# A change to a kernel

A Trainium2 kernel in Tile. Each change is traced through the code before it is run; then its result is given, and at the end why.

## The inputs

From the reference program:

~~~python
D_MODEL = 1024
BATCH = 1
SEQ = 128
DEPTH = 1
DEC_BATCH = 1
DEC_SEQ = 512
PAST_LEN = 128
GRID_W = 64
N_HEADS = 16
N_KV_HEADS = 4
HEAD_DIM = 64
ATT_WIDTH = N_HEADS * HEAD_DIM
KV_WIDTH = N_KV_HEADS * HEAD_DIM
CONV_WIDTH = D_MODEL
CONV_K = 3
D_FF = 2816
Q_BLOCK = 128
ROPE_THETA = 10000.0
AXIS_DIM = HEAD_DIM // 2
N_ADA = 6
EPS = 1e-6
IN_SPLITS = (ATT_WIDTH, KV_WIDTH, KV_WIDTH, CONV_WIDTH, CONV_WIDTH, CONV_WIDTH, D_MODEL, D_MODEL)
IN_WIDTH = 3 * CONV_WIDTH + ATT_WIDTH + 2 * KV_WIDTH + 2 * D_MODEL
kernel_name = "hybrid_diffusion_prefix_gqa_shortconv_step"
_drawn_inputs = setup_inputs
def setup_inputs(seed: int = 0) -> dict:
    key = jax.random.key(seed)
    ks = jax.random.split(key, 24)
    f32 = jnp.float32
    nrm = lambda k, shape, s: (jax.random.normal(k, shape, f32) * s)
    gain = lambda k, shape: 1.0 + 0.05 * jax.random.normal(k, shape, f32)
    return {
        "x_prompt": nrm(ks[0], (BATCH, SEQ, D_MODEL), 1.0),
        "x_sample": nrm(ks[1], (DEC_BATCH, DEC_SEQ, D_MODEL), 1.0),
        "cache_k": nrm(ks[2], (DEC_BATCH, DEPTH, PAST_LEN, N_KV_HEADS, HEAD_DIM), 1.0),
        "cache_v": nrm(ks[3], (DEC_BATCH, DEPTH, PAST_LEN, N_KV_HEADS, HEAD_DIM), 1.0),
        "c": nrm(ks[4], (DEC_BATCH, D_MODEL), 1.0),
        "c_ctx": nrm(ks[5], (D_MODEL,), 1.0),
        "w_ada": nrm(ks[6], (DEPTH, D_MODEL, N_ADA * D_MODEL), 0.5 * D_MODEL ** -0.5),
        "b_ada": nrm(ks[7], (DEPTH, N_ADA * D_MODEL), 0.01),
        "g_pre1": gain(ks[8], (DEPTH, D_MODEL)),
        "g_post1": gain(ks[9], (DEPTH, D_MODEL)),
        "g_pre2": gain(ks[10], (DEPTH, D_MODEL)),
        "g_post2": gain(ks[11], (DEPTH, D_MODEL)),
        "w_in": nrm(ks[12], (DEPTH, D_MODEL, IN_WIDTH), D_MODEL ** -0.5),
        "q_norm": gain(ks[13], (DEPTH, HEAD_DIM)),
        "k_norm": gain(ks[14], (DEPTH, HEAD_DIM)),
        "w_att_out": nrm(ks[15], (DEPTH, ATT_WIDTH, D_MODEL), ATT_WIDTH ** -0.5),
        "conv_w": nrm(ks[16], (DEPTH, CONV_K, CONV_WIDTH), CONV_K ** -0.5),
        "w_conv_out": nrm(ks[17], (DEPTH, CONV_WIDTH, D_MODEL), CONV_WIDTH ** -0.5),
        "w_o": nrm(ks[18], (DEPTH, D_MODEL, D_MODEL), D_MODEL ** -0.5),
        "w_up": nrm(ks[19], (DEPTH, D_MODEL, 2 * D_FF), D_MODEL ** -0.5),
        "conv_ffn": nrm(ks[20], (DEPTH, CONV_K, 2 * D_FF), CONV_K ** -0.5),
        "w_down": nrm(ks[21], (DEPTH, D_FF, D_MODEL), D_FF ** -0.5),
    }
def setup_inputs(seed=0):
    import zlib
    import numpy as np
    out = dict(_drawn_inputs(seed))
    spreads = {}
    factors = {'cache_k': 8.0,
     'cache_v': 8.0,
     'b_ada': 3.529,
     'g_post1': 3.463,
     'g_pre2': 2.903,
     'g_post2': 3.943,
     'q_norm': 8.0}
    for name, (base, spread) in spreads.items():
        noise = np.random.default_rng([zlib.crc32(name.encode()), seed]).standard_normal(out[name].shape)
        drawn = base * np.exp(spread * noise) if base else spread * noise
        out[name] = __import__('jax').numpy.asarray(drawn.astype(out[name].dtype))
    for name, factor in factors.items():
        out[name] = (out[name] * factor).astype(out[name].dtype)
    return out
~~~

## The kernel

This version passes the check below. Parts that the changes do not touch are left out, as marked.

~~~python
import math
from contextlib import ExitStack
import numpy as np
import concourse.bass as bass
import concourse.tile as tile
from concourse import mybir
from concourse.masks import make_identity
from concourse._compat import with_exitstack
F32 = mybir.dt.float32
F32R = mybir.dt.float32r
AF = mybir.ActivationFunctionType
ALU = mybir.AluOpType
# ... lines 13 to 16 left out
NTOK = 640
# ... lines 18 to 20 left out
NKV = 4
# ... lines 22 to 24 left out
HALF = NCOL // 2
# ... lines 26 to 53 left out
def trunk_layer(ctx, tc, x_prompt, x_sample, cache_k, cache_v, c, c_ctx, w_ada, b_ada, g_pre1, g_post1, g_pre2,
# ... lines 55 to 57 left out
    V, S, G, PE = nc.vector, nc.scalar, nc.gpsimd, nc.tensor
# ... lines 59 to 67 left out
    const = ctx.enter_context(tc.tile_pool(name="const", bufs=1))
    wp = ctx.enter_context(tc.tile_pool(name="wp", bufs=3))
    ra = ctx.enter_context(tc.tile_pool(name="ra", bufs=1))
    dp = ctx.enter_context(tc.tile_pool(name="dp", bufs=1, space=bass.MemoryType.DRAM))
    early = ExitStack()
    ps = early.enter_context(tc.tile_pool(name="ps", bufs=3, space=bass.MemoryType.PSUM))
# ... lines 74 to 76 left out
    def nm(s):
        cnt[0] += 1
        return f"{s}_{cnt[0]}"
    def region(pool, tag, shape, dtype, name):
        return pool.tile([128] + shape, dtype, tag=tag, name=name)
    def ps2():
        return ps.tile([128, 1024], F32, tag="s2", name=nm("s2"), bufs=3)
    def ps1():
        return psa.tile([128, 512], F32, tag="s1", name=nm("s1"), bufs=2)
# ... lines 86 to 90 left out
    def raw_tile():
        return wp.tile([128, 1024], F32, tag="raw", name=nm("raw"), bufs=3)
    class Unit:
        def __init__(self, parts, n):
            self.parts, self.n = parts, n
        def at(self, k, c0=0, cols=None):
            a = k * self.n + c0
            return tuple(x[:, a:a + (self.n if cols is None else cols)] for x in self.parts)
    def split(raw, eng):
        n = raw.shape[1]
        hi = wp.tile([128, 1024], F32R, tag="whi", name=nm("whi"), bufs=3)
        lo = wp.tile([128, 1024], F32R, tag="wlo", name=nm("wlo"), bufs=3)
        S.activation(hi[:, :n], raw, AF.Copy)
        eng.tensor_tensor(out=lo[:, :n], in0=raw, in1=hi[:, :n].bitcast(F32), op=ALU.subtract)
        return hi, lo
    def fetch(i):
        while len(state["raw"]) < min(i, len(units), state["limit"]):
# ... lines 108 to 111 left out
            state["raw"].append(raw)
    def cut_upto(m, eng=V):
        while len(state["cut"]) < min(m, len(units), state["limit"]):
            w, k0, nk, c0, n = units[len(state["cut"])]
            raw = state["raw"][len(state["cut"])]
            state["cut"].append(Unit(split(raw[:, :nk * n], eng), n))
    def next_unit(eng=V):
        i = state["next"]
        state["next"] += 1
        fetch(i + 3)
        cut_upto(i + 2, eng)
        return state["cut"][i]
    def mm3(out, ah, al, bh, bl, start, stop):
        PE.matmul(out, ah, bh, start=start, stop=False)
        PE.matmul(out, ah, bl, start=False, stop=False)
        PE.matmul(out, al, bh, start=False, stop=stop)
    def gemm_block(out, unit, xh, xl, blk):
        b0, b1 = BLKS[blk]
        for k in range(KT):
            wh, wl = unit.at(k)
            mm3(out[:, OFF + b0:OFF + b1], wh, wl, xh[:, k, b0:b1], xl[:, k, b0:b1], k == 0, k == KT - 1)
    def gemm(xh, xl):
        unit, out = next_unit(), ps2()
        for blk in range(2):
            gemm_block(out, unit, xh, xl, blk)
        return out[:, OFF:OFF + NTOK]
    ident = const.tile([128, 128], F32, name="ident")
    make_identity(nc, ident)
    sel = const.tile([128, 32], F32, name="sel")
    V.reduce_sum(sel, ident.rearrange("p (j c) -> p c j", c=32), axis=AX.X)
    mhalf = const.tile([128, 8], F32, name="mhalf")
    G.memset(mhalf, -0.5)
    s32 = const.tile([128, 32 * KT + 30], F32, name="s32")
    G.memset(s32, 0.0)
    svec = s32[:, 0:32 * KT].rearrange("p (k c) -> p k c", c=32)
    feat = const.tile([128, 120], F32, name="feat")
    F_B, F_PRE1, F_POST1, F_PRE2, F_POST2, F_CONV = 16, 64, 72, 80, 88, 96
# ... lines 149 to 154 stand in the diff
    UL = region(ra, "r1", [KT, NTOK], F32R, "UL")
    def rstd_of(ssq, n, inv, pool):
        var = pool.tile([128, n], F32, tag=f"var{n}", name=nm("var"), bufs=NT)
        r = pool.tile([128, n], F32, tag=f"rstd{n}", name=nm("rstd"), bufs=NT)
        G.tensor_scalar(out=var, in0=ssq, scalar1=inv, scalar2=EPS, op0=ALU.mult, op1=ALU.add)
        G.tensor_tensor(out=r, in0=var, in1=mhalf[:, :n], op=ALU.pow)
        return r
    def ada_load(raw, c0):
        nc.sync.dma_start(raw.rearrange("p (k c) -> p k c", c=128), w_ada[:, c0:c0 + 128].rearrange("(k p) c -> p k c", p=128))
    def ada_mm(out, raw, row=0, start=True, stop=True):
        for k in range(KT):
            j = 32 * (k % 4)
            PE.matmul(out[j:j + 32, :], s32[:, 32 * k + 30 - row:32 * k + 62 - row], raw[:, k * 128:(k + 1) * 128], start=start and k < 4,
                      stop=stop and k >= 4, tile_position=(0, j))
    ada_raw = {}
    def ada2_load(i):
        ada_raw[i] = raw_tile()
        ada_load(ada_raw[i], (2, 4, 3, 5)[i // KT] * D + (i % KT) * 128)
    def ada2_mm(i, p=None):
        p = (ps1() if p is None else p)[:, 0:128]
        for n in range(2):
            ada_mm(p, ada_raw[2 * i + n], 2 * ((2 * i + n) % 16), n == 0, n == 1)
        return p
    def ada2_keep(i, p, acc):
        a = acc[:, i // KT * 128:i // KT * 128 + 128]
        if i % KT == 0:
            V.tensor_copy(a, p)
        else:
            V.tensor_tensor(out=a, in0=a, in1=p, op=ALU.add)
    def ada2_fold(acc):
        p = ps1()
        for i in range(2):
            PE.matmul(p[:, 32 * i:32 * i + 32], acc[:, i * 128:(i + 1) * 128], sel, start=True, stop=True)
# ... lines 188 to 195 left out
    def mod_rows(i0, n, pool, pt):
        m = n * 2 * KT
        PE.transpose(pt[0:m, 0:128], mod[:, i0:i0 + n].rearrange("p i r f -> p (i r f)"), ident)
        mrow = pool.tile([64, 128], F32, tag="mrow", name=nm("mrow"), bufs=1)
        V.tensor_copy(mrow[0:m, :], pt[0:m, 0:128])
# ... lines 201 to 205 left out
    kvp_ = atts.enter_context(tc.tile_pool(name="kv", bufs=1))
    fixed = ctx.enter_context(ExitStack())
    fixed.enter_context(tc.manual_schedule(engines={mybir.EngineType.PE, mybir.EngineType.Activation, mybir.EngineType.DVE}))
    with tc.tile_pool(name="pro", bufs=2) as pro, tc.manual_schedule(engines={mybir.EngineType.SP}):
# ... lines 210 to 212 left out
        for _ in range(WARM):
            PE.transpose(wps[:, 0:128], ident, ident)
        def load_rows(srcs, eng):
            rows = pro.tile([72, 128], F32, tag="rows", name=nm("rows"), bufs=2)
            n = 0
            for src in srcs:
                m = src.shape[0] * src.shape[1] // 128
                eng.dma_start(rows[n:n + m, :], src.rearrange("o (k p) -> (o k) p", p=128))
                n += m
            return rows[0:n, :]
# ... lines 223 to 225 left out
        def araw_tile():
            return pro.tile([128, 1024], F32, tag="araw", name=nm("araw"), bufs=4)
# ... lines 228 to 237 left out
        ada_loads(0, [araw_tile() for _ in range(2)])
        fetch(1)
        ada_loads(1, [araw_tile() for _ in range(2)])
        fetch(3)
        def features():
            ptr = ps1()
            PE.transpose(ptr[:, 0:72], rows1, ident[0:72, 0:72])
# ... lines 245 to 254 left out
        def square(t):
            junk = pro.tile([128, D], F32, tag="junk", name=nm("junk"), bufs=1)
            ssq = pro.tile([128, 1], F32, tag="ssq", name=nm("ssq"), bufs=NT)
            S.activation(junk, XT[:, t, :], AF.Square, accum_out=ssq)
            rs[t] = rstd_of(ssq, 1, 1.0 / D, pro)
        def normal(t):
            xns[t] = pro.tile([128, D], F32, tag="xn", name=nm("xn"), bufs=XB)
            V.tensor_scalar(out=xns[t], in0=XT[:, t, :], scalar1=rs[t], scalar2=None, op0=ALU.mult)
        def x_turn(t):
            p = xps[t] = ps2()
            for k in range(KT):
                PE.transpose(p[:, k * 128:(k + 1) * 128], xns[t][:, k * 128:(k + 1) * 128], ident)
        def x_copy(t, hf):
            src = xps[t].rearrange("p (k c) -> p k c", c=128)[:, 4 * hf:4 * hf + 4]
            dst = xT[:, 4 * hf:4 * hf + 4, t * 128:(t + 1) * 128]
            if t > 0 and hf == 0:
                S.activation(dst, src, AF.Copy)
            else:
                V.tensor_copy(dst, src)
        def ada1_mm(g, i):
# ... lines 275 to 278 left out
            for k in range(KT):
                j, raw, m = 32 * (k % 4), araws[g][i * n + k * n // KT], k % (KT // n) * 128 * n
                PE.matmul(out[j:j + 32, :], s32[:, 32 * k + 30:32 * k + 62], raw[:, m:m + 128 * n], start=k < 4, stop=k >= 4,
                          tile_position=(0, j))
        def ada1_copy(g):
            n = len(GROUPS[g])
            es[g] = pro.tile([128, 512], F32, tag="e", name=nm("e"))
            S.activation(es[g][:, 0:256 * n], pas[g][:, 0:256 * n], AF.Copy)
        def ada1_fold(g):
            n, pa = len(GROUPS[g]), pas[g]
            for i in range(2 * n):
                PE.matmul(pa[:, 2 * i:2 * i + 2], es[g][:, i * 128:(i + 1) * 128], sel[:, 0:2], start=True, stop=True)
# ... lines 291 to 295 left out
        def modulate(f):
            u = pro.tile([128, NTOK], F32, tag="u", name=nm("u"))
# ... lines 298 to 300 left out
            S.activation(UH[:, f, :], u, AF.Copy)
            V.tensor_tensor(out=UL[:, f, :], in0=u, in1=UH[:, f, :].bitcast(F32), op=ALU.subtract)
        def kv_mm(f, ts):
            for t in ts:
                sl = slice(t * 128, (t + 1) * 128)
                mm3(kvp[t], UH[:, f, sl], UL[:, f, sl], *state["cut"][f].at(0), f == 0, f == KT - 1)
# ... lines 307 to 310 left out
        VV = kvp_.tile([128, 6, 256], F32, name="VV")
        def k_turn(t, kd, p):
            for h in range(4):
                PE.transpose(p[:, h * 128:(h + 1) * 128], kd[:, h].rearrange("p s d -> p (s d)"), ident)
        def k_done(t, p):
# ... lines 316 to 318 left out
            S.activation(kh, p, AF.Copy)
            V.tensor_tensor(out=kl, in0=p, in1=kh.bitcast(F32), op=ALU.subtract)
# ... lines 321 to 352 left out
        kv01, kv23, kv4a = ps2(), ps2(), ps2()
# ... lines 354 to 362 left out
        for f in range(KT):
# ... lines 364 to 370 left out
            if f == 2:
                nc.sync.dma_start(VV[:, 0, :], cache_v.rearrange("t h d -> t (h d)"))
# ... lines 373 to 385 left out
            if f == 0:
                ada_loads(3, [XT[:, 4, :]] + [araw_tile() for _ in range(3)])
            kv_mm(f, (0, 1))
            if f + 1 < KT:
                g = {0: 1, 1: 2, 3: 3, 5: 4, 6: 5}.get(f)
                if g:
                    ada1_fold(g)
                modulate(f + 1)
            else:
                cut_upto(10)
            kv_mm(f, (2, 3, 4))
            if f == KT - 3:
                V.tensor_scalar(out=gains[0], in0=gains[0], scalar1=HD ** -0.5, scalar2=None, op0=ALU.mult)
                for i in range(2):
                    for a in range(2):
                        V.tensor_tensor(out=tabs[i][:, :, 0, a * 32:a * 32 + 32], in0=rt[:, :, 0, a * 32:a * 32 + 32],
                                        in1=gains[i][:, :, a * 32:a * 32 + 32].broadcast_to((128, 4, 32)), op=ALU.mult)
                        for hf in range(2):
                            d0, s0 = a * 32 + hf * 16, a * 32 + (1 - hf) * 16
                            V.tensor_tensor(out=tabs[i][:, :, 1, d0:d0 + 16], in0=rt[:, :, 1, d0:d0 + 16],
                                            in1=gains[i][:, :, s0:s0 + 16].broadcast_to((128, 4, 16)), op=ALU.mult)
            if f == KT - 2:
                cut_upto(9)
                p = ps1()
                k_turn(5, ck, p)
                k_done(5, p)
                ptr = ps1()
                PE.transpose(ptr[:, 0:48], rows2, ident[0:48, 0:48])
                V.tensor_copy(feat[:, 72:120], ptr[:, 0:48])
                V.tensor_scalar(out=feat[:, F_POST1:F_POST2 + KT], in0=feat[:, F_POST1:F_POST2 + KT], scalar1=D ** 0.5, scalar2=None,
                                op0=ALU.mult)
# ... lines 417 to 422 stand in the diff
        def rotate(pz, t, i, out, tm, eng=G):
            z = pz.rearrange("p (h d) -> p h d", d=HD)
            if t == 0:
                V.tensor_tensor(out=out, in0=z, in1=gains[i].broadcast_to((128, 4, HD)), op=ALU.mult)
                return
            z5, t5 = z.rearrange("p h (a s e) -> p h a s e", a=2, s=2), tm.rearrange("p h (a s e) -> p h a s e", a=2, s=2)
            sn = tabs[i][:, t - 1, 1, :].rearrange("p (a s e) -> p a s e", a=2, s=2)
            for hf in range(2):
                V.tensor_tensor(out=t5[:, :, :, hf, :], in0=z5[:, :, :, 1 - hf, :],
                                in1=sn[:, :, hf, :].unsqueeze(1).broadcast_to((128, 4, 2, 16)), op=ALU.mult)
            V.tensor_tensor(out=out, in0=z, in1=tabs[i][:, t - 1:t, 0, :].broadcast_to((128, 4, HD)), op=ALU.mult)
            eng.tensor_tensor(out=out, in0=out, in1=tm, op=ALU.add)
        def squares(pz):
            sq = at.tile([128, 4, HD], F32, tag="z", name=nm("sq"), bufs=ZB)
            S.activation(sq, pz.rearrange("p (h d) -> p h d", d=HD), AF.Square)
            return sq
        def factors(sq, rstd):
            ssq = at.tile([128, 4], F32, tag="ssq", name=nm("ssq"), bufs=NT)
            V.reduce_sum(ssq, sq, axis=AX.X)
            G.tensor_scalar(out=ssq, in0=ssq, scalar1=1.0 / HD, scalar2=EPS, op0=ALU.mult, op1=ALU.add)
            G.tensor_tensor(out=rstd, in0=ssq, in1=mhalf[:, :4], op=ALU.pow)
        QH, QL, rq, qfs = {}, {}, {}, {}
        def q_begin(g):
            rq[g] = at.tile([128, NT, 4], F32, tag="rq", name=nm("rq"), bufs=2)
            QH[g], QL[g] = (at.tile([128, 2, NTOK], F32R, tag=x, name=nm(x), bufs=2) for x in ("QH", "QL"))
        def q_part(pz, g, t, ks):
            sl = slice(t * 128, (t + 1) * 128)
            for k in ks:
                mm3(pz, UH[:, k, sl], UL[:, k, sl], *state["cut"][KT + 2 * g + k // 4].at(k % 4), k == 0, k == KT - 1)
        def q_rotate(pz, g, t, eng=G):
            tm = at.tile([128, 4, HD], F32, tag="z", name=nm("zt"), bufs=ZB)
            qf = qfs[g, t] = at.tile([128, 4, HD], F32, tag="qf", name=nm("qf"), bufs=2)
            rotate(pz, t, 0, qf, tm, eng)
        def q_turn(g, t, p=None):
            p = ps1() if p is None else p
            for i in range(2):
                PE.transpose(p[:, i * 128:(i + 1) * 128], qfs[g, t][:, 2 * i:2 * i + 2].rearrange("p h d -> p (h d)"), ident)
            src = p[:, 0:256].rearrange("p (i c) -> p i c", i=2)
            qh, ql = (x[g][:, :, t * 128:(t + 1) * 128] for x in (QH, QL))
            S.activation(qh, src, AF.Copy)
            def low():
                V.tensor_tensor(out=ql, in0=src, in1=qh.bitcast(F32), op=ALU.subtract)
            return low
        def q_turn_both(g):
            p = ps2()
            for t in range(2):
                for i in range(2):
                    PE.transpose(p[:, 512 * t + i * 128:512 * t + (i + 1) * 128], qfs[g, t][:, 2 * i:2 * i + 2].rearrange("p h d -> p (h d)"),
# ... lines 471 to 473 left out
            def parts():
                S.activation(qh, src, AF.Copy)
                V.tensor_tensor(out=ql, in0=src, in1=qh.bitcast(F32), op=ALU.subtract)
            return parts
        def scores(outs, g, pi, qs, kh, kl, ks):
            for n, (kk, q) in enumerate(((kh, QH[g]), (kl, QH[g]), (kh, QL[g]))):
                for h in range(2):
                    rows = slice(64 * h, 64 * h + 64)
                    PE.matmul(outs[h], q[rows, pi, qs], kk[rows, g, ks], start=n == 0, stop=n == 2, tile_position=(64 * h, 0))
# ... lines 483 to 506 left out
            ring_used(2)
            return lambda: ada2_keep(i, p, acc)
        ring_load(3)
        warm = at.tile([128, 1], F32, name="warm", bufs=1)
        S.activation(warm, mhalf[:, 0:1], AF.Exp)
        kds, kfs, rks, sqs, pzs = {}, {}, {}, {}, {}
        def k_rotate(t):
            if t in (0, 2):
                room = wide([128, 2, NKV, HD], "room")
                kf, tm = room[:, 0], room[:, 1]
                kds[t] = wide([128, NKV, 2, HD], "room")
            else:
                room = at.tile([128, 5, 256], F32, tag="PT", name=nm("room"), bufs=3)
                kf, tm = (room[:, i, :].rearrange("p (h d) -> p h d", d=HD) for i in range(2))
                kds[t] = room[:, 2:4, :].rearrange("p a (b s d) -> p (a b) s d", s=2, d=HD)
            kfs[t] = kf
            rks[t] = at.tile([128, 4], F32, tag="rk", name=nm("rk"), bufs=NT)
            rotate(kvp[t][:, 0:256], t, 1, kf, tm, V if t in (1, 3) else G)
        def k_copies(t):
            sqs[t] = squares(kvp[t][:, 0:256])
            S.activation(VV[:, 5 if t == 0 else t, :], kvp[t][:, 256:512], AF.Copy)
        def k_factors(t):
            factors(sqs.pop(t), rks[t])
        def k_double(t):
            if t == 1:
                for i in range(2):
                    G.tensor_tensor(out=kds[t][:, :, i, :], in0=kfs[t], in1=rks[t].unsqueeze(2).broadcast_to((128, NKV, HD)), op=ALU.mult)
                return
# ... lines 535 to 540 stand in the diff
            p = ps2()[:, 0:512]
            k_turn(t, kds[t], p)
            k_done(t, p)
        def q_first(t):
            pzs[t] = ps1()[:, 0:256]
            q_part(pzs[t], 0, t, range(KT))
        def q_rotate_first(t):
            q_rotate(pzs[t], 0, t, V)
            sqs["q", t] = squares(pzs[t])
        def q_factors(t):
            factors(sqs.pop(("q", t)), rq[0][:, t, :])
        PT = {}
        def small(tag, n=1, bufs=4):
            return at.tile([128, n], F32, tag=tag, name=nm(tag), bufs=bufs)
        def cut_hi(i):
            raw = state["raw"][i]
            hi, lo = (wp.tile([128, 1024], F32R, tag=x, name=nm(x), bufs=3) for x in ("whi", "wlo"))
            S.activation(hi, raw, AF.Copy)
            def low(a=0, b=1024):
                V.tensor_tensor(out=lo[:, a:b], in0=raw[:, a:b], in1=hi[:, a:b].bitcast(F32), op=ALU.subtract)
                if b == 1024:
                    ring_used(1)
            state["cut"].append(Unit((hi, lo), units[i][4]))
            return low
        class Step:
            def __init__(self, g, place=None):
                self.g, self.place = g, place
                self.ctx = place is None
                self.pr = {}
                if self.ctx:
                    p = ps2().rearrange("p (h i c) -> p h i c", h=2, c=128)
                    for i in range(2):
                        scores([p[:, h, i, :] for h in range(2)], g, i, slice(0, 128), KCH, KCL, slice(0, 128))
                    self.sc = p[:, :, 0:2, :].rearrange("p h i c -> p i h c")
                else:
                    qh, pi, qi = place
                    q0 = NCTX + qh * 256 + qi * 128
                    both = [ps2(), ps2()]
                    for b0, b1 in BLKS:
                        scores([x[:, OFF + b0:OFF + b1] for x in both], g, pi, slice(q0, q0 + 128), KH, KL, slice(b0, b1))
                    self.sc = [x[:, OFF:OFF + NTOK] for x in both]
            def most(self, h):
                if self.ctx:
                    self.mx = small("mxc", 4, 1)
                    V.tensor_reduce(out=self.mx.rearrange("p (i h) -> p i h", h=2), in_=self.sc, axis=AX.X, op=ALU.max, negate=True)
                    V.tensor_tensor(out=self.mx, in0=self.mx, in1=rq[self.g][:, 0, :], op=ALU.mult)
                    return
                qh, pi, qi = self.place
                mx = small("mx")
                V.tensor_reduce(out=mx, in_=self.sc[h], axis=AX.X, op=ALU.max, negate=True)
                rs = rq[self.g][:, 1 + 2 * qh + qi, 2 * pi + h:2 * pi + h + 1]
                V.tensor_tensor(out=mx, in0=mx, in1=rs, op=ALU.mult)
                self.pr[h] = (mx, rs)
            def exps(self, h):
                if self.ctx:
                    pr, self.sm = at.tile([128, 4, 128], F32, tag="pr", name=nm("pr"), bufs=4), small("smc", 4, 1)
                    for i in range(4):
                        S.activation(pr[:, i, :], self.sc[:, i // 2, i % 2, :], AF.Exp, bias=self.mx[:, i:i + 1],
                                     scale=rq[self.g][:, 0, i:i + 1], accum_out=self.sm[:, i:i + 1])
                    self.pr = pr
                    return
                mx, rs = self.pr[h]
                pr, sm = wide([128, NTOK]), small("sm")
                S.activation(pr, self.sc[h], AF.Exp, bias=mx, scale=rs, accum_out=sm)
                self.pr[h] = (pr, sm)
            def shares(self, h):
                if self.ctx:
                    V.reciprocal(self.sm, self.sm)
                    G.tensor_tensor(out=self.pr, in0=self.pr, in1=self.sm.unsqueeze(2).broadcast_to((128, 4, 128)), op=ALU.mult)
                    return
                pr, sm = self.pr[h]
                V.reciprocal(sm, sm)
# ... lines 613 to 618 stand in the diff
                        PE.transpose(p[:, i * 128:(i + 1) * 128], self.pr[:, i, :], ident)
                    dst = PT[self.g, "c"] = at.tile([128, 4, 128], F32, tag="PT", name=nm("PT"), bufs=3)
                    return lambda: S.activation(dst, p[:, 0:512].rearrange("p (h c) -> p h c", c=128), AF.Copy)
                qh, pi, qi = self.place
                for k in range(5):
                    PE.transpose(p[:, k * 128:(k + 1) * 128], self.pr[h][:, k * 128:(k + 1) * 128], ident)
                if qi == 0:
                    PT[self.g, qh, pi, h] = at.tile([128, 5, 256], F32, tag="PT", name=nm("PT"), bufs=3)
                dst = PT[self.g, qh, pi, h][:, :, qi * 128:(qi + 1) * 128]
                src = p[:, 0:640].rearrange("p (k c) -> p k c", c=128)
# ... lines 629 to 634 stand in the diff
                for h in range(4):
                    o = 64 * (h % 2)
                    PE.matmul(pv[o:o + 64, (h // 2) * 128:(h // 2) * 128 + 128], VV[:, 5, vcol], pt[:, h, :], start=True, stop=True,
                              tile_position=(0, o))
                dst, lo = AH[:, 2 * g:2 * g + 2, 0:128], AL[:, 2 * g:2 * g + 2, 0:128]
                src = pv[:, 0:256].rearrange("p (h c) -> p h c", c=128)
            else:
                qh, pi = divmod(pair, 2)
                pts = [PT.pop((g, qh, pi, h)) for h in range(2)]
                for k in range(5):
                    for h in (0, 1):
                        PE.matmul(pv[64 * h:64 * h + 64, 0:256], VV[:, k, vcol], pts[h][:, k, :], start=k == 0, stop=k == 4,
                                  tile_position=(0, 64 * h))
                q0 = NCTX + qh * 256
                dst, lo = AH[:, 2 * g + pi, q0:q0 + 256], AL[:, 2 * g + pi, q0:q0 + 256]
                src = pv[:, 0:256]
            return (lambda: S.activation(dst, src, AF.Copy),
                    lambda: V.tensor_tensor(out=lo, in0=src, in1=dst.bitcast(F32), op=ALU.subtract))
        def gate_part(p, c0, c1, ks):
            for k in ks:
                mm3(p, *state["cut"][16].at(k), UH[:, k, c0:c1], UL[:, k, c0:c1], k == 0, k == KT - 1)
        q_first(0)
        k_rotate(0)
        k_copies(0)
        k_rotate(2)
        k_factors(0)
        k_copies(2)
        k_rotate(4)
# ... lines 663 to 673 left out
        keep = ada_use(0, ps2())
        p = ps2()[:, 0:512]
# ... lines 676 to 694 left out
        q_part(pz, 0, 3, range(4))
        last = Step(0)
        last.most(0)
        k_into(1)
        k_into(3)
        low = q_turn(0, 2)
        low()
        q_part(pz, 0, 3, range(4, KT))
        last.exps(0)
        last.shares(0)
        def third(pz=pz):
            q_factors(2)
            q_rotate(pz, 0, 3)
            sq = squares(pz)
            after2.append(lambda: factors(sq, rq[0][:, 3, :]))
        after1, after2 = [], []
        n_ada, halves = 1, []
        q_begin(1)
        CUTS = {(0, 1): 10, (0, 2): 11, (0, 8): 12, (1, 2): 13, (1, 8): 14, (2, 2): 15, (2, 8): 16, (3, 6): 17}
        for g in range(NKV):
            if g and g + 1 < NKV:
                q_begin(g + 1)
            for i in range(0 if g else 1, 9):
                low1, low2, late_hi, end = [], [], [], []
                st = Step(g) if i == 0 else Step(g, ((i - 1) // 4, (i - 1) // 2 % 2, (i - 1) % 2))
                first = {0: (g, 2), 5: (g, 4)}.get(i)
                then = {2: (g, 3), 5: (g + 1, 0), 7: (g + 1, 1)}.get(i)
                if then and then[0] == NKV:
# ... lines 723 to 735 stand in the diff
                for f in low1 + ([] if second else halves):
                    f()
                if not second:
                    halves = []
                qt = None
                if g + 1 < NKV and i in (3, 5, 7):
                    qt = (g + 1, (i - 3) // 2)
                elif i == 0 or i == (2 if g else 1):
                    qt = (g, 3 if i == 0 else 4)
                blk = (i - 3) // 2 if g + 1 == NKV and i in (3, 5, 7) else None
                if i in (4, 6, 8) or (i == 1 and g):
                    hi, lo = values(*((g - 1, 3) if i == 1 else (g, (i - 4) // 2)))
                    late_hi.append(hi)
                    low2.append(lo)
                if qt:
                    pz = ps1()[:, 0:256]
                    q_part(pz, *qt, range(4))
                if blk is not None:
                    c0, c1 = 256 * blk, min(256 * blk + 256, NTOK)
                    pz = ps1()[:, 0:c1 - c0]
                    gate_part(pz, c0, c1, range(4))
                st.shares(0)
                for f in after1:
                    f()
                copy = last.turned(0)
                if last.ctx:
                    copy()
                else:
                    copy(i == 2 or (qt is None and blk is None))
# ... lines 765 to 771 left out
                if blk is not None:
                    gate_part(pz, c0, c1, range(4, KT))
                if not st.ctx:
                    st.shares(1)
                if second:
                    copy = last.turned(1)
                    low2.append(q_turn(*then))
                    copy()
                if (g, i) in CUTS:
                    low = cut_hi(CUTS[g, i])
                    if start:
                        halves = [low]
                    elif i == 2:
                        low2 += halves
                        low2.append(lambda low=low: low(0, 512))
                        halves = [lambda low=low: low(512, 1024)]
                    else:
                        end.append(low)
# ... lines 790 to 795 left out
                if not last.ctx and not second:
# ... lines 797 to 803 left out
                if qt and not start:
                    def rotation(pz=pz, qt=qt):
                        q_rotate(pz, *qt)
                        sq = squares(pz)
                        after2.append(lambda: factors(sq, rq[qt[0]][:, qt[1], :]))
                    if i == 2:
                        after1.append(rotation)
                    else:
                        rotation()
                if blk is not None:
                    S.activation(gate0[:, c0:c1], pz, AF.Copy)
# ... lines 815 to 817 left out
        gate1 = ps2()
        def gate1_part(blk, ks):
            b0, b1 = BLKS[blk]
            for k in ks:
                mm3(gate1[:, OFF + b0:OFF + b1], *state["cut"][17].at(k), UH[:, k, b0:b1], UL[:, k, b0:b1], k == 0, k == KT - 1)
# ... lines 823 to 831 left out
        hi, lo = values(NKV - 1, 3)
        hi()
        lo()
        gate1_part(1, range(4, KT))
    atts.close()
    rb = ctx.enter_context(tc.tile_pool(name="rb", bufs=1))
# ... lines 838 to 840 left out
    sm_ = ctx.enter_context(tc.tile_pool(name="sm", bufs=2))
    S.activation(MA[:, KT - 1, :], gate1[:, OFF:OFF + NTOK], AF.Sigmoid)
    single.close()
    pools = [ctx.enter_context(tc.tile_pool(name="pa", bufs=1, side="right", space=bass.MemoryType.PSUM))]
    def bank(i):
        if i >= 2 and len(pools) == 1:
            early.close()
            pools.append(ctx.enter_context(tc.tile_pool(name="pb", bufs=1, space=bass.MemoryType.PSUM)))
        return pools[i >= 2].tile([128, 512], F32, tag=f"b{i}", name=nm(f"b{i}"))
    cut, raws, pair, TT = {}, {}, {}, {}
    def hi_of(key, raw, to=None):
        n = raw.shape[1]
        if to is None:
            to = tuple(wp.tile([128, 1024], F32R, tag=x, name=nm(x), bufs=3)[:, :n] for x in ("whi", "wlo"))
        cut[key] = (raw, *to)
        S.activation(to[0], raw, AF.Copy)
    def lo_of(key):
        raw, hi, lo = cut[key]
        V.tensor_tensor(out=lo, in0=raw, in1=hi.bitcast(F32), op=ALU.subtract)
    def block(out, key, half, right, start, stop):
        _, hi, lo = cut[key]
        wh, wl = (y[:, half * 512:half * 512 + 512] for y in (hi, lo))
        th, tl = TT[right]
        for k in range(4):
            ws = slice(k * 128, (k + 1) * 128)
            for n, (p, q) in enumerate(((wh, th), (wh, tl), (wl, th))):
                PE.matmul(out, p[:, ws], q[:, k, :], start=start and k == 0 and n == 0, stop=stop and k == 3 and n == 2,
                          skip_group_check=True)
    def temp(tag):
        return sm_.tile([128, HALF], F32, tag=tag, name=nm(tag), bufs=1)
    def copied(j, tag, b, n=HALF):
        t = pair[j, tag] = temp(tag)[:, 0:n]
        S.activation(t, pair[j][b], AF.Copy)
    def added(dst, j, tag, b):
        V.tensor_tensor(out=dst, in0=pair[j][b], in1=pair.pop((j, tag)), op=ALU.add)
    def minus(out, a, b):
        V.tensor_tensor(out=out, in0=a, in1=b, op=ALU.subtract)
    def minus_both(out, a, b):
        V.scalar_tensor_tensor(out=out, in0=a, scalar=-1.0, in1=b, op0=ALU.mult, op1=ALU.subtract)
# ... lines 880 to 895 left out
    def whole(out, name):
        hi, lo = TT["m" + name]
        V.tensor_tensor(out=out, in0=hi.bitcast(F32), in1=lo.bitcast(F32), op=ALU.add)
    def right_of(name, x):
        hi, lo = TT["m" + name]
        S.activation(hi, x, AF.Copy)
        V.tensor_tensor(out=lo, in0=x, in1=hi.bitcast(F32), op=ALU.subtract)
# ... lines 903 to 906 left out
    def plain_gemm(n, hi, lo, xh, xl):
        outs = []
        for h, (b0, b1) in enumerate(BLKS):
            outs.append(bank((2 * n + h) % 8)[:, 0:HT])
            for k in range(KT):
                ws = slice(k * 128, (k + 1) * 128)
                mm3(outs[h], hi[:, ws], lo[:, ws], xh[:, k, b0:b1], xl[:, k, b0:b1], k == 0, k == KT - 1)
# ... lines 914 to 923 left out
        raw = raws[key] = raw_tile()
# ... lines 925 to 933 left out
        s1, s2, s3, s4 = (MS[:, i * 512:(i + 1) * 512] for i in range(4))
# ... lines 935 to 946 left out
    def mix(m, extra):
        d0, d1 = mrows(m)
        nxt = m + 1 if m + 1 < NP else None
        pair["m", m] = tuple(bank((3 * m + i) % 8)[:, 0:HT] for i in range(3))
        def step(x):
            b = 1 if x == "A12" else 2 if x in ("S1", "S4") else 0
            part, half = PLACE[x]
            block(pair["m", m][b], ("m", m, part), half, "m" + RIGHT[x], x in ("A11", "A12", "S1"), True)
# ... lines 955 to 999 left out
    def mix_last(m):
        S.activation(mrows(m)[1][:, 0:HT], pair["m", m][0], AF.Copy)
# ... lines 1002 to 1006 left out
    for j in range(KT):
# ... lines 1008 to 1023 left out
        outs = plain_gemm(j, *unit.parts, AH, AL)
        for out, (b0, b1) in zip(outs, BLKS):
            if j < 2:
                times(MA[:, j, b0:b1], out, MA[:, KT - 2 + j, b0:b1])
            else:
                S.activation(MA[:, j, b0:b1], out, AF.Copy)
# ... lines 1030 to 1041 left out
        S.activation(x, x, AF.Sigmoid, scale=sign)
    def b_hi(i, x):
        S.activation(BH[:, i, :], x, AF.Copy)
    def b_lo(i, x):
        minus(BL[:, i, :], x, BH[:, i, :].bitcast(F32))
    for m, (x, i) in enumerate(PAIRS):
        ex = {}
        def also(slot, f, *args):
            ex.setdefault(slot, []).append(lambda: f(*args))
        before = PAIRS[m - 1] if m else (None, None)
        e, o = 2 * before[1] if m else 0, 2 * before[1] + 1 if m else 0
        if before[0] in ("GA", "GC"):
# ... lines 1054 to 1059 left out
        elif before[0] == "X":
# ... lines 1061 to 1063 left out
            also(1, lambda: S.activation(y0, c0, AF.Copy, scale=taps_of(e)[1]))
            also(1, lambda: S.activation(y1, c1, AF.Copy, scale=taps_of(o)[1]))
# ... lines 1066 to 1084 left out
    for j in range(KT):
# ... lines 1086 to 1093 left out
        _, hi, lo = cut["v", j]
        outs = plain_gemm(j + 2, hi, lo, BH, BL)
# ... lines 1096 to 1098 left out
        V.tensor_tensor(out=sg, in0=sg, in1=MA[:, j, :], op=ALU.add)
        mh, ml = MH[j // 4][:, j % 4, :], ML[j // 4][:, j % 4, :]
        S.activation(mh, sg, AF.Copy)
# ... lines 1102 to 1105 left out
    UFS = [x[:, 0:4 * NCOL].rearrange("p (k c) -> p k c", c=NCOL) for x in r7]
# ... lines 1107 to 1121 left out
    def right_hi(name, src, a=0, b=HALF):
        S.activation(TT[name][0][:, :, a:b], QUAD[src][:, :, a:b], AF.Copy)
    def right_lo(name, src, a=0, b=HALF):
        V.tensor_tensor(out=TT[name][1][:, :, a:b], in0=QUAD[src][:, :, a:b], in1=TT[name][0][:, :, a:b].bitcast(F32), op=ALU.subtract)
    def bload(dst, which, row):
        r0 = (which * 2 + row) * KT
        nc.sync.dma_start(dst.rearrange("p (f c) -> p f c", c=128),
# ... lines 1129 to 1136 left out
    def ffn_taps(p):
        for i, a, b in cuts:
            PE.transpose(p[:, a:b], rows3[0:b - a, i, :], ident[0:b - a, 0:b - a])
        V.tensor_copy(cffn, p[:, 0:132])
        neg = cffn.rearrange("p (d o) -> p d o", d=3)[:, :, NJ:]
        V.tensor_scalar(out=neg, in0=neg, scalar1=-1.0, scalar2=None, op0=ALU.mult)
    PA, PB, ssq, roots = {}, {}, {}, {}
    def sq_a(t):
        ssq[t] = sm_.tile([128, 3], F32, tag="ssq", name=nm("ssq"), bufs=NT)
        S.activation(TX[:, 4, 0:512], PA[t], AF.Square, accum_out=ssq[t][:, 0:1])
        G.tensor_scalar(out=ssq[t][:, 0:1], in0=ssq[t][:, 0:1], scalar1=D * EPS, scalar2=None, op0=ALU.add)
    def scaled(t, i):
        cs = slice(i * 512, (i + 1) * 512)
        V.tensor_tensor(out=TX[:, 2 + t % 2, cs], in0=(PA, PB)[i][t], in1=WR[:, 1 if t == 0 else 0, cs], op=ALU.mult)
    def root(t, ssum, add):
        r = roots[t] = sm_.tile([128, 1], F32, tag="root", name=nm("root"))
        if add is None:
# ... lines 1154 to 1162 left out
        V.scalar_tensor_tensor(out=h, in0=TX[:, 2 + t % 2, :], scalar=roots[t], in1=h, op0=ALU.mult, op1=ALU.add)
# ... lines 1164 to 1168 left out
        V.tensor_scalar(out=TX[:, t % 2, :], in0=WR[:, 2 + t % 3, :], scalar1=roots[t], scalar2=None, op0=ALU.mult)
# ... lines 1170 to 1172 left out
    def turn2(t, hf):
        p = turned[t, hf] = bank((t, 5 if t == 0 else t - 1)[hf])
        for k in range(4):
            PE.transpose(p[:, k * 128:(k + 1) * 128], TX[:, t % 2, (4 * hf + k) * 128:(4 * hf + k + 1) * 128], ident)
    def modulated(t, hf):
        row = 1 if t == 0 else 0
        c0 = 1 if t == 0 else 2 + t * 128
        for k in range(4):
            f = 4 * hf + k
            dst, src = UFS[hf][:, k, c0:c0 + 128], turned[t, hf][:, k * 128:(k + 1) * 128]
            sc, sh = mod[:, 1, row, f:f + 1], mod[:, 2, row, f:f + 1]
            if k < 3 - hf:
                S.activation(dst, src, AF.Identity, scale=sc, bias=sh)
            else:
                V.tensor_scalar(out=dst, in0=src, scalar1=sc, scalar2=sh, op0=ALU.mult, op1=ALU.add)
# ... lines 1188 to 1193 left out
    def up_load(dst, o):
        nc.sync.dma_start(dst.rearrange("p (k c) -> p k c", c=128), w_up[:, o * 128:(o + 1) * 128].rearrange("(k p) c -> p k c", p=128))
# ... lines 1196 to 1214 left out
    def plain_copy(j, tok, i):
        dst = crows(j)[i][:, tok * HALF:(tok + 1) * HALF]
        S.activation(dst, plain_out[j, tok, i], AF.Copy, scale=(1.0, -1.0)[i])
# ... lines 1218 to 1231 left out
    def product(j, x):
        b = 1 if x in ("A12", "S1", "S4") else 0
        part, half = PLACE[x]
        block(pair[j][b], (j, part), half, RIGHT[x], x in ("A11", "A12", "S1"), True)
# ... lines 1236 to 1241 left out
    def tap_mid(j, i):
        y, o = acts(j)[0][i], i * NJ + j
        S.activation(y, crows(j)[i][:, 1:1 + NACT], AF.Copy, scale=cffn[:, 44 + o:45 + o])
# ... lines 1245 to 1254 left out
        V.tensor_tensor(out=ys[0], in0=ys[0], in1=ys[1], op=ALU.mult)
        if j < NJ - 4:
            nc.sync.dma_start(actd[j], ys[0])
    def act_hi(j):
        ys, parts = acts(j)
        S.activation(parts[0], ys[0], AF.Copy)
    def act_lo(j, eng=V):
        ys, parts = acts(j)
        eng.tensor_tensor(out=parts[1], in0=ys[0], in1=parts[0].bitcast(F32), op=ALU.subtract)
# ... lines 1264 to 1266 left out
            raw = dn["raw"][q] = raw_tile()
            nc.sync.dma_start(raw.rearrange("p (k c) -> p k c", c=512),
                              w_down[q * 256:(q + 1) * 256, 0:512].rearrange("(k p) c -> p k c", p=128))
    def down_hi(q):
        if "wd" not in room:
            room["wd"] = rb.tile([128, 2, 1024], F32R, tag="r7b", name="WD")
        S.activation(room["wd"][:, 0, :], dn["raw"][q], AF.Copy)
    def down_lo(q, eng=V):
        hi, lo = (room["wd"][:, i, :] for i in range(2))
        eng.tensor_tensor(out=lo, in0=dn["raw"][q], in1=hi.bitcast(F32), op=ALU.subtract)
# ... lines 1277 to 1279 left out
    def down(k, late=False):
        if dn["pms"] is None:
# ... lines 1282 to 1287 left out
        for n, (i, h) in enumerate(((0, 0), (0, 1), (1, 0))):
            for t in range(NT):
                c0 = 0 if t == 0 else 1 + t * 128
                PE.matmul(dn["pms"][t], acts(k)[1][i][:, c0:c0 + 128], w[h], start=False, stop=n == 2 and k == NJ - 1)
    def strassen(j):
        f, nxt = j - FLAG, j + 1 if j + 1 < NJ else None
        g = NJ - FLAG if nxt is None else None
        cg, cv = crows(j)
        pair[j] = tuple(bank(n)[:, 0:HALF] for n in BANKS[j])
# ... lines 1297 to 1365 left out
    def last_copy(j):
        S.activation(crows(j)[1][:, 0:HALF], pair[j][0], AF.Copy)
# ... lines 1368 to 1371 left out
        raw = raws["o", q] = raw_tile()
# ... lines 1373 to 1378 left out
    for q in range(4):
        us.append(next_unit())
# ... lines 1381 to 1401 left out
        for t in range(NT):
            if q == 0:
                PA[t] = bank(t)
            for k in (2 * q, 2 * q + 1):
                sl = slice(t * 128, (t + 1) * 128)
                mm3(PA[t], MH[k // 4][:, k % 4, sl], ML[k // 4][:, k % 4, sl], *us[q].at(k % 2), k == 0, k == KT - 1)
    KORDER = (0, 1, 2, 3, 6, 7, 4, 5)
    def wo_step(t, i):
        k = KORDER[i]
        sl = slice(t * 128, (t + 1) * 128)
        if i == 0:
            PB[t] = bank(5 + t % 3)
        mm3(PB[t], MH[k // 4][:, k % 4, sl], ML[k // 4][:, k % 4, sl], *half[k // 2].at(k % 2), i == 0, i == KT - 1)
# ... lines 1415 to 1545 left out
    def act_of(k):
        ahead = 2 if k < 6 else 5
        act_fetch(k + 3 + ahead)
        while got[1] < min(k + ahead, NJ - 4):
            c = got[1] % 8
            S.activation(AHB[:, c, :], AFB[:, c, :], AF.Copy)
            V.tensor_tensor(out=ALB[:, c, :], in0=AFB[:, c, :], in1=AHB[:, c, :].bitcast(F32), op=ALU.subtract)
            got[1] += 1
        return AHB[:, k % 8, :], ALB[:, k % 8, :]
    def finish(n, t, pm):
        row = 1 if t == 0 else 0
        cs = slice(n * 512, (n + 1) * 512)
        S.activation(JK[:, t % 2, :], pm, AF.Square, accum_out=ssqs[:, t, n:n + 1])
        V.tensor_tensor(out=EX[:, t, cs], in0=pm, in1=G2[:, row, cs], op=ALU.mult)
# ... lines 1560 to 1566 left out
        for i in range(2):
            cs = slice(i * 512, (i + 1) * 512)
# ... lines 1569 to 1572 left out
    def again(i, ts):
        k = NJ - 4 + i
        for t in ts:
            wd_step(pms[t], t, acts(k)[1], us[i // 2].at(i % 2), i == 0, False)
# ... lines 1577 to 1580 left out
    us.append(state["cut"][state["next"]])
# ... lines 1582 to 1600 left out
    pms.append(bank(BANKS[NJ - 1][0]))
# ... lines 1602 to 1611 left out
    us.append(next_unit())
# ... lines 1613 to 1624 left out
    for q in range(NU):
        us.append(next_unit())
        for k in (2 * q, 2 * q + 1):
            av[k] = act_of(k)
            if q < NU - tail:
                for t in range(NT):
                    wd_step(pms[t], t, av[k], us[2 + q].at(k % 2), False, False)
    for t in range(NT):
        for k in range(2 * (NU - tail), 2 * NU):
            wd_step(pms[t], t, av[k], us[2 + k // 2].at(k % 2), False, k == 2 * NU - 1)
# ... lines 1635 to 1639 left out
def kernel(**inputs):
# ... lines 1641 to 1650 left out
    for name, a in arrays.items():
        args.append(nc.dram_tensor(name, a.shape, _mybir.dt.from_np(a.dtype), kind="ExternalInput").ap())
    for i, (shape, dtype) in enumerate(_OUTS):
        dt = _mybir.dt.from_np(_np.dtype(dtype))
        args.append(nc.dram_tensor(f"out_{i}_dram", shape, dt, kind="ExternalOutput").ap())
# ... lines 1656 to 1659 left out
~~~

## The check

Each version is built for the chip and then run in the instruction-level simulator with its race detector on. The run must end, and the outputs must be finite and agree with the reference within bounds. A version can fail by a data race, a semaphore race, a deadlock, NaN or inf, wrong values, a read of memory that it has not written, or a refusal by the build. The simulator fills memory that was never written with NaN and refuses most reads of bytes that still belong to an earlier tile. Tile gives a tile its slot at its first write; tiles of one tag take their slots in the order in which the code first writes them, while other ready work may be reordered; a deadlock over slots is found when the kernel is built.

## Change 1, to the kernel above

~~~diff
--- before.py
+++ after.py
@@ -149,6 +149,7 @@
     scsh = const.tile([128, KT, 4], F32, name="scsh")
     mod = const.tile([128, 4, 2, KT], F32, name="mod")
     bct = dp.tile([64, 128], F32, name="bct")
+    vd = dp.tile([128, 256], F32, name="vd")
     hd = dp.tile([NT, 128, D], F32, name="hd")
     actd = dp.tile([NJ, 128, NACT], F32, name="actd")
     UH = region(ra, "r0", [KT, NTOK], F32R, "UH")
@@ -417,6 +418,7 @@
         state["next"] = KT
     AH = region(ra, "r2", [KT, NTOK], F32R, "AH")
     AL = region(ra, "r3", [KT, NTOK], F32R, "AL")
+    VR = AL[:, 6:8, :].rearrange("p k c -> p (k c)")[:, 0:1024].bitcast(F32).rearrange("p (j c) -> p j c", j=4)
     with tc.tile_pool(name="att", bufs=2) as at:
         def wide(shape, s="pr"):
             return at.tile(shape, F32, tag="pr", name=nm(s), bufs=4)
@@ -535,6 +537,9 @@
             for h in range(NKV):
                 S.activation(kds[t][:, h], kfs[t][:, h:h + 1, :].broadcast_to((128, 2, HD)), AF.Copy, scale=rks[t][:, h:h + 1])
             if t == 0:
+                nc.sync.dma_start(vd, VV[:, 5, :])
+                for i in range(4):
+                    nc.sync.dma_start(VR[32 * i:32 * i + 32], vd.rearrange("(j a) c -> a j c", a=32))
                 nc.sync.dma_start(new_v.rearrange("t h d -> t (h d)"), VV[:, 5, :])
                 nc.sync.dma_start(new_k, kds[t][:, :, 0, :])
         def k_into(t):
@@ -613,6 +618,9 @@
                 G.tensor_tensor(out=pr, in0=pr, in1=sm.broadcast_to((128, NTOK)), op=ALU.mult)
                 self.pr[h] = pr
             def turned(self, h):
+                if self.ctx and self.g < 3:
+                    dst = PT[self.g, "c"] = at.tile([128, 4, 128], F32, tag="PT", name=nm("PT"), bufs=3)
+                    return lambda: V.transpose(dst.rearrange("p h c -> p (h c)"), self.pr.rearrange("p h c -> p (h c)"))
                 p = ps2()
                 if self.ctx:
                     for i in range(4):
@@ -629,6 +637,25 @@
                 return lambda v=False: V.tensor_copy(dst, src) if v else S.activation(dst, src, AF.Copy)
         def values(g, pair=None):
             vcol = slice(g * HD, (g + 1) * HD)
+            if pair is None and g < 3:
+                pt = PT.pop((g, "c")).rearrange("p (i h) (j b) -> p h j i b", h=2, b=32)
+                pq = [ps2() for _ in range(2)]
+                for j in range(4):
+                    for i in range(4):
+                        rows = slice(32 * i, 32 * i + 32)
+                        for h in range(2):
+                            PE.matmul(pq[i // 2][64 * h:64 * h + 64, 512 * (i % 2):512 * (i % 2) + 64], VR[rows, j, vcol], pt[rows, h, j],
+                                      start=j == 0, stop=j == 3, tile_position=(32 * i, 64 * h))
+                dsts, lows = ([x[:, 2 * g:2 * g + 2, 64 * n:64 * n + 64].rearrange("p i (q b) -> p q i b", b=32) for n in range(2)]
+                              for x in (AH, AL))
+                srcs = [p.rearrange("p (q c) -> p q c", q=2)[:, :, 0:64].rearrange("p q (i b) -> p q i b", b=32) for p in pq]
+                def high():
+                    for n in range(2):
+                        S.activation(dsts[n], srcs[n], AF.Copy)
+                def low():
+                    for n in range(2):
+                        V.tensor_tensor(out=lows[n], in0=srcs[n], in1=dsts[n].bitcast(F32), op=ALU.subtract)
+                return high, low
             pv = ps1()
             if pair is None:
                 pt = PT.pop((g, "c"))
@@ -723,13 +750,17 @@
                     then = None
                 if first:
                     low1.append(q_turn(*first))
-                if i == 2:
+                if i == 2 and g == 3:
                     hi, lo = values(g)
                     hi()
                     low1.append(lo)
                 for h in range(1 if st.ctx else 2):
                     st.most(h)
                     st.exps(h)
+                if i == 2 and g < 3:
+                    hi, lo = values(g)
+                    hi()
+                    low1.append(lo)
                 start, second = g == 0 and i == 1, g == 0 and i == 2
                 if start:
                     low1.append(third)
~~~

### Trace

1. The diff, hunk by hunk.
 - `vd`: a [128, 256] DRAM tile from `dp`.
 - `VR`: an F32 view [128, 4, 256] over flat columns 0:1024 of `AL[:, 6:8, :]` (tag r3).
 - `k_double(0)`: five new SP DMAs, `VV[:, 5, :]` to `vd`, then `vd` to the four 32-partition slices of `VR`.
 - `turned`: a context step with g < 3 takes a `PT` tile and uses `V.transpose`, with no `ps2()`.
 - `values`: for g < 3 without a pair, two `ps2()` tiles, 32 row-tiled matmuls, and two-part `high` and `low`.
 - Main loop, i == 2, g < 3: `values(g)` moves behind `most`/`exps`.

2. Does the view fit? `AL[:, 6:8, :]` flattens to 2 * 640 = 1280 columns. The slice 0:1024 covers k = 6 entirely and 384 columns of k = 7; with j = 4 it gives c = 256. Each slice `VR[32*i:32*i+32]` is [32, 4, 256], and `vd.rearrange("(j a) c -> a j c", a=32)` is also [32, 4, 256]. Both sides are F32, so SP performs no cast, and dim 0 alone carries partitions. Result: VR[32i+a, j, c] = V[32j+a, c], for every i.

3. Are the bytes ready? `VV[:, 5, :]` is written by `k_copies(0)`; the existing `new_v` DMA reads the same slice in the same branch. The Trainium skill's DMA page says two DMAs on one queue are unordered and a dependent one needs the first's completion semaphore. `vd` is a Tile tile, written as a whole and then read, so that dependency is tracked. The PE reads of `VR` follow the DMA writes through the same tile `AL`.

4. Does the new early first write of r3 collide with an older r3 tile? `AL` now gets its slot at `k_double(0)` rather than at the first `values`. The lines naming older r3 tiles are left out. The prologue data that is printed, `XT` and `xT`, is last used in the loop over f, before this point. No printed access to an older region follows.

5. Does anything write `AL[:, 6:8]` while `VR` is still needed? Writes go to rows 2g and 2g+1. For g = 0, 1, 2 these are rows 0 to 5; `values(2, 3)`, issued at g = 3, i = 1, touches row 5. Row 6 is first written by `values(3)` at g = 3, i = 2. The last read of `VR` is `values(2)` at g = 2, i = 2. That is earlier in code, and the overwrite is a tracked write after read. Columns not covered by `VR` are written by `values(3)` as before.

6. The DVE transpose. `self.pr` is [128 queries, 4 * 128]. The skill's Vector page gives 32x32 blocks, each transposed independently, SBUF to SBUF. Thus dst[32i+a, head, 32j+b] = pr[32i+b, head, 32j+a]: partition group i holds query block i, row a is a key inside block j, and b is a query. The output is F32 in SBUF, as is the input. The writer of `pr` is the GpSimd multiply in `shares`, earlier in code. `copy()` runs at once, as `last.ctx` is true.

7. The contraction. `pt` becomes [p, h, j, i, b] with head = 2i + h. For j = 0, i = 0, h = 0: lhsT `VR[0:32, 0, vcol]` is [32, 64]; the moving operand is [32, 2, 32], 64 columns. The sum over a of V[32j+a, d] times the share of query 32i+b, accumulated over j = 0..3, is the full 128-key product. Last trip, j = 3, i = 3, h = 1: rows 96:128, output `pq[1][64:128, 512:576]`, position (96, 64). The position matches the operands' start partitions. The output is 2-D with 64 elements while the moving operand is 2 by 32. Element counts agree; whether the builder demands equal ranks is not printed.

8. Different row tiles in one bank? The skill's PSUM page says row tiles may not access one bank at the same time, even two TensorE writes. Each `ps2()` is 1024 F32, two banks. i = 0 and 1 use banks 0 and 1 of `pq[0]`; i = 2 and 3 use banks 0 and 1 of `pq[1]`. Every row tile therefore has its own bank. Inside a bank, h = 0 and h = 1 use partitions 0:64 and 64:128 of one row tile, so `start` clears separate quadrants. Each group keeps its bits from j = 0 to 3. No collision arises.

9. The read-back. `srcs[n]` is [p, q, i, b], with q the bank and i the head pair. `dsts[n]` takes `AH[:, 2g+pair, 64n + 32q + b]`. Query block 2n + q is exactly the matmul index i, since it was split as i // 2 and i % 2. All 128 partitions and 64 columns per bank were written. `low` has one PSUM input and one SBUF input, which is legal.

10. Can three s2 slots deadlock? At i = 2 the step takes two slots for `both`. Before the change `values` used s1; now `pq` needs two s2. All readers of `both` (`most` on DVE, `exps` on ACT) precede `pq` in code, so two slots become free without needing any later PE work. `exps` needs two "pr" slots of four: step 1's two live ones plus these two make four, and the context `pr` was released by the transpose at i = 1. `high` follows `exps` on ACT and `low` is run from `low1` before `turned(0)` asks for another s2. Had `values` stayed ahead of `exps`, four s2 tiles would be wanted at once; the move avoids that. A `ps2` held by the left-out lines would still leave the two slots of `both`.

11. `PT` order. The context `PT` is first written at i = 1 and popped at i = 2, as earlier; the number of `PT` tiles and their order are unchanged. For g = 3 the old path remains, with its own `PT` via ACT and `values(3)` at the old position.

12. Does F32 data in an F32R tile matter? `VR` is read as F32 against F32 `pt`, so no rounding is needed. Later F32R readers of rows 6 and 7 see what `low` of g = 3 wrote. A builder check that counts every writer of `AL` cannot be settled from the printed lines.

13. Weighing. Indices, banks, slots and lifetimes close. The riskiest new access is the row-tiled write into `pq`, closed by the column offset `512 * (i % 2)` with `pq[i // 2]`. What remains is possible refusal over operand rank, tile shape or F32R provenance, none shown. The forecast is a pass.

Verdict before the run: it passes the check (chance of passing: 75 in 100).

### Result

The version passed the check. It also gave the right result on a Trainium2 chip.

## Why change 1 passed

A near version deadlocked:

~~~text
DeadlockException: Deadlock detected!
Tile raw_192_1184 (needed by I-1185, InstDMACopy from kernel.py::164) is waiting for a slot of tag 'raw' of pool 'wp' (bufs=3); all of that tag's slots are held by raw_103_697, raw_131_844, raw_132_846.
Tile s2_178_1100 (needed by I-1105, InstMatmult from kernel.py::647) is waiting for a slot of tag 's2' of pool 'ps' (bufs=3); all of that tag's slots are held by s2_175_1085, s2_176_1086, s2_177_1099.
If the tiles on a line above must be live at the same time, raise bufs= for their tag or give some of them another tag.
  line 1683, in kernel: with _tile.TileContext(nc, schedule_with_timeline_sim=True) as tc:
~~~

From that version to this one:

~~~diff
--- before.py
+++ after.py
@@ -751,5 +751,5 @@
                 if first:
                     low1.append(q_turn(*first))
-                if i == 2:
+                if i == 2 and g == 3:
                     hi, lo = values(g)
                     hi()
@@ -758,4 +758,8 @@
                     st.most(h)
                     st.exps(h)
+                if i == 2 and g < 3:
+                    hi, lo = values(g)
+                    hi()
+                    low1.append(lo)
                 start, second = g == 0 and i == 1, g == 0 and i == 2
                 if start:
~~~

The weakest place is tag `s2` with `bufs=3`. At i == 2 `Step` takes two tiles, `both = [ps2(), ps2()]`, and `values(g)` takes two more, `pq = [ps2() for _ in range(2)]`. Four fit only if one of the first pair is released before `pq[1]` is first written.

The passing order arranges that: `st.most(h)` and `st.exps(h)`, the readers of `both`, precede `if i == 2 and g < 3:`. `pq[0]` takes the third slot, and `pq[1]` follows once a tile of `both` has been read.

The near version called `values(g)` and `hi()` first. Its message shows s2_178_1100, needed by the matmul I-1105, waiting while s2_175_1085, s2_176_1086 and s2_177_1099 hold the tag. By creation order these are likely `pq[1]`, `both` and `pq[0]`.

`tc.manual_schedule` lists Activation and PE, so `hi()` stays ahead of `exps` on ScalarE. `hi()` needs matmuls with `stop=j == 3`, which PE cannot reach past I-1105, while `both` needs `exps`. The line for raw_192_1184 is likely a consequence further on. The rule comes from the message (three slots, all held) and the code's order.

The group g == 3 may stay early because it takes `ps1()` for its output.

The trace in hindsight. Step 10 decided it: it counted four `s2` tiles against three slots and predicted the near version's failure from the order of `values` and `exps`. Step 5 is false in "Columns not covered by `VR` are written by `values(3)`": the uncovered columns are 384:640 of row 7, and `values(NKV - 1, 3)` writes them; the unpaired call writes 0:128 of rows 6 and 7. The lifetime conclusion stands. Step 4 rested on left-out lines for the older tenants of r3. The pass settles that doubt, the operand-rank doubt of step 7 and the F32R provenance doubt of step 12 for this build, and the chip run gave the right result too.

To carry over. When a change moves an output from one PSUM tag to another under a fixed engine order, count the tiles of the new tag live at that point, and check that the readers of the older ones stand ahead of any instruction waiting on the extra tile.
